# A change to a kernel

A Trainium2 kernel in raw Bass. Each change is traced through the code before it is run; then its result is given, and at the end why.

## The inputs

From the reference program:

~~~python
D_MODEL = 1024
BATCH = 1
SEQ = 256
DEPTH = 2
CHUNK = 64
N_MIXERS = 3
ALPHA = (2.0 * DEPTH) ** 0.25
BETA = (8.0 * DEPTH) ** -0.25
LN_EPS = 1e-5
RMS_EPS = 1e-6
SC_WIDTH = 3
MLA_HEADS = 8
QK_NOPE = 128
QK_ROPE = 64
V_HEAD = 128
Q_LORA = 3 * D_MODEL // 8
KV_LORA = D_MODEL // 4
ROPE_THETA = 10000.0
Q_BLOCK = 128
CONF_WIDTH = 31
D_FF = 4 * D_MODEL
N_A = len(range(0, DEPTH, N_MIXERS))
N_B = len(range(1, DEPTH, N_MIXERS))
N_C = len(range(2, DEPTH, N_MIXERS))
N_A_LAYERS = DEPTH // 2
N_B_LAYERS = DEPTH - N_A_LAYERS
EPS = 1e-6
D_RNN = D_MODEL
RG_HEADS = 4
RG_BLOCK = D_RNN // RG_HEADS
CONV_W = 4
RG_C = 8.0
HEAD_DIM = 128
N_HEADS = D_MODEL // HEAD_DIM
D_ATT = N_HEADS * HEAD_DIM
MOBA_BLOCK = 256
MOBA_TOPK = 3
Q_CHUNK = 16
NEG_INF = -1e30
_drawn_inputs = setup_inputs
def setup_inputs(seed=0):
    out = dict(first_inputs(seed))
    for name, value in second_inputs(seed + 1).items():
        if name != "x":
            out[name + "_2"] = value
    return out
def setup_inputs(seed=0):
    import zlib
    import numpy as np
    out = dict(_drawn_inputs(seed))
    spreads = {}
    factors = {'mla_g_q': 8.0,
     'mla_g_kv': 8.0,
     'mla_w_uk': 2.856,
     'norm_g_2': 8.0,
     'rg_conv_b_2': 7.553,
     'rg_b_a_2': 8.0,
     'rg_b_x_2': 8.0,
     'kv_norm_g_2': 8.0,
     'kv_mod_b_2': 8.0,
     'final_norm_g_2': 2.82}
    for name, (base, spread) in spreads.items():
        noise = np.random.default_rng([zlib.crc32(name.encode()), seed]).standard_normal(out[name].shape)
        drawn = base * np.exp(spread * noise) if base else spread * noise
        out[name] = jnp.asarray(drawn.astype(out[name].dtype))
    for name, factor in factors.items():
        out[name] = (out[name] * factor).astype(out[name].dtype)
    return out
~~~

## The kernel

This version passes the check below. Parts that the changes do not touch are left out, as marked.

~~~python
from contextlib import ExitStack
import concourse.bass as bass
import numpy as np
from concourse import mybir
F32 = mybir.dt.float32
F32R = mybir.dt.float32r
ALU = mybir.AluOpType
ACT = mybir.ActivationFunctionType
AXX = mybir.AxisListType.X
P = 128
SEQ, D, D_FF = 256, 1024, 4096
TB = SEQ // P
KT = D // P
HEADS = 8
NOPE, ROPE = 128, 64
Q_LORA, KV_LORA = 384, 256
QT, CT = Q_LORA // P, KV_LORA // P
RG_C = 8.0
ALPHA = 4.0 ** 0.25
LN_EPS, RMS_EPS = 1e-5, 1e-6
NEG_INF = -1e30
GT = 2
FFG = D_FF // (GT * P)
MXG = D // (GT * P)
SCMODS = 2
NMOD = 2 * FFG
PIECE = 2048
# ... lines 28 to 37 stand in the diff
        t.append(((phase, kind, n), cols))
    for g in range(MXG):
        for kind in "ChB":
            add("sc", kind, g)
        if 0 < g <= MXG - TAIL["sc"]:
            add("sc", "down", g - 1)
    for g in range(MXG - TAIL["sc"], MXG):
        add("sc", "down", g)
    def ff(phase):
        for g in range(FFG):
            add(phase, "up", g)
            if 0 < g <= FFG - TAIL[phase]:
                add(phase, "down", g - 1)
        for g in range(FFG - TAIL[phase], FFG):
            add(phase, "down", g)
    ff("ff0")
    add("mla", "dkv", 0)
    for n in range(2):
        add("mla", "dq", n, KT // 2 * Q_LORA)
    add("mla", "kpe", 0)
    add("mla", "uk", 0)
    add("mla", "uv", 0)
    for g in range(MXG):
        add("mla", "q", g, 2 * GT * QT * P)
    for g in range(MXG):
        add("mla", "down", g)
    ff("ff1")
    for g in range(MXG + 1):
        if g < MXG:
            add("rg", "u", g)
# ... lines 68 to 75 stand in the diff
        for g in range(MXG):
            for k in kind:
                add("mo", k, g)
    for g in range(MXG):
        add("mo", "down", g)
    return t
PIECES = piece_table()
COLS = [c for _, c in PIECES]
PI = {key: n for n, (key, _) in enumerate(PIECES)}
def carries_mod(phase, kind, g):
    if phase == "sc":
        return kind == "B" and g in (1, 2)
    return phase in ("ff0", "ff1") and (kind == "up" and g >= 2 or kind == "down" and g == FFG - 1)
def stream_table():
    t, m = [], 0
    for n, (key, _) in enumerate(PIECES):
# ... lines 92 to 97 left out
AT = {item: n for n, item in enumerate(STREAM)}
WIDTH = [COLS[n] if kind == "w" else PIECE for kind, n in STREAM]
def unit_table():
# ... lines 101 to 110 left out
    for g in range(MXG):
        t.extend(("sc", kind, g) for kind in "ChB")
    norm("ln0")
    t.extend(("ff0", g) for g in range(FFG))
    norm("ln1")
# ... lines 116 to 121 left out
    norm("ln2")
    t.extend(("ff1", g) for g in range(FFG))
# ... lines 124 to 131 left out
    t.extend([("rs2kv", 0, 0), ("rs2kv", 0, 1), ("mo", "v", 0, 0), ("rs2kv", 1, 0), ("rs2kv", 1, 1)])
# ... lines 133 to 139 left out
UN = {key: n for n, key in enumerate(UNITS)}
def down_table():
    t = []
    for phase, groups in GROUPS.items():
        t.extend((phase, g, b) for g in range(groups - TAIL[phase]) for b in range(TB))
        t.extend((phase, g, b) for b in range(TB) for g in range(groups - TAIL[phase], groups))
    return t
DN = {key: n for n, key in enumerate(down_table())}
def last_unit(phase, kind, n):
# ... lines 149 to 152 left out
    return {"kpe": ("mla", "kpe"), "uk": ("mla", "k", 3), "uv": ("mla", "v", 1, 1),
            "ax": ("rg", "x", n), "v": ("mo", "v", TB - 1, n // 2)}.get(kind, (phase, kind, n))
LAYER_NORMS = {"ln0": TB, "ln1": TB, "latent": 2, "ln2": TB, "ln3": TB}
SQUARES = {"rs1": TB, "rs2": TB, "rs3": TB}
ROOTS = {"ln0": TB, "ln1": TB, "latent": 2, "ln2": TB, "ln3": 2 * TB, "rs2": TB, "rs3": TB}
HIDDEN = {"sc": MXG, "ff0": FFG, "ff1": FFG, "rg": MXG}
SIGNALS = {
    "relu": {"ff0": FFG, "ff1": FFG},
    "hidden_high": HIDDEN,
    "hidden_low": HIDDEN,
    "y_read": {p: TB for p in GROUPS},
# ... lines 164 to 166 left out
    "x_ready": {"ln0": TB, "ln1": TB, "ln2": TB, "ln3": TB, "rg": TB, "mo": TB},
    "z_ready": {"rs1": TB, "rs2": TB},
    "xT_high": {p: 4 for p in ("init", "ln0", "ln1", "ln2", "rs1", "rs2kv", "rs2")},
    "xT_low": {p: 4 for p in ("rs1", "rs2kv", "rs2")},
# ... lines 171 to 177 left out
def nth(signal, phase, i=0):
    count = 0
    if SIGNALS[signal].get("ln3") == 2 * TB:
        phase, i = {"ln3": ("ln3", 2 * i), "rs1": ("ln3", 2 * i + 1)}.get(phase, (phase, i))
# ... lines 182 to 194 left out
MOD = {name: KT * n for n, name in enumerate(["shift0", "scale0", "gate0", "shift1", "scale1", "gate1",
                                              "kv_shift", "kv_scale"])}
def build(nc, weights, x_in, cols_in, consts_in, rows_in, out):
    with ExitStack() as ctx:
# ... lines 199 to 205 left out
        xT_h = sb("xT_h", [P, KT, SEQ], F32R)
        xT_l = sb("xT_l", [P, KT, SEQ], F32R)
# ... lines 208 to 216 left out
        hT_h = sb("hT_h", [P, HRING * GT, SEQ], F32R)
        hT_l = sb("hT_l", [P, HRING * GT, SEQ], F32R)
# ... lines 219 to 236 left out
        A0, A1, AK, HBA, HBX, C4 = (prm[:, n, :] for n in range(6))
# ... lines 238 to 248 left out
        modulation = {"rs1": (lambda kt: A0[:, kt:kt + 1], lambda kt: mcol("shift0", kt)),
                      "rs2kv": (lambda kt: AK[:, kt:kt + 1], lambda kt: mcol("kv_shift", kt)),
# ... lines 251 to 279 left out
            return bank[UN[key] % PBANKS]
        def await_product(eng, *key):
            eng.wait_ge(product, UN[key] + 1)
        def await_evacuated(eng, *key):
            eng.wait_ge(evacuated[UN[key] % PBANKS], UN[key] // PBANKS + 1)
        def evacuates(*key):
            return evacuated[UN[key] % PBANKS]
        def await_piece_used(eng, n):
            phase, kind, i = PIECES[n][0]
            if kind == "down":
                eng.wait_ge(summed, DN[phase, i, TB - 1] + 1)
            elif kind in ("dq", "dkv"):
                eng.wait_ge(latent, TB if kind == "dkv" else 2 * TB)
# ... lines 293 to 299 stand in the diff
            return xT_h, xT_l, h % (GT * HRING) if phase == "mo" else h
        area_v = area_f.rearrange("p (b n) -> p b n", b=TB)
        q_all = flat(rows).rearrange("p (h s) -> p h s", s=SEQ)
        def q_tile(phase, h):
            return q_all[:, h if phase == "mla" else h % (2 * GT), :]
        def o_gate(h):
            return q_all[:, 2 * GT + h % (2 * GT), :]
        block = ctx.enter_context(nc.Block())
        @block.sync
        def _(sp):
            def load_row(slot, which, semaphore):
                sp.dma_start(rows[:, slot, :], rows_in[which, :].partition_broadcast(P)).then_inc(semaphore, 16)
            sp.dma_start(x[:, :, :], x_in.rearrange("(b p) d -> p b d", p=P)).then_inc(x_in_done, 16)
# ... lines 313 to 315 left out
            for s, (kind, n) in enumerate(STREAM):
# ... lines 317 to 322 left out
                which = {("sc", "down", 0): 0, ("ff0", "up", 8): 1, ("ff1", "up", 0): 2, ("ff1", "up", 8): 3}.get(key)
                if which is not None:
                    if which in (1, 3):
                        sp.wait_ge(S["x_ready"], nth("x_ready", f"ln{which - 1}", TB - 1))
# ... lines 327 to 337 left out
        def _(pe):
# ... lines 339 to 357 left out
            def up(n, key, tile0=0, kts=KT, xh=xT_h, xl=xT_l):
# ... lines 359 to 370 left out
            def across(n, key, kts, width, c0=0, stride=None, xh=xT_h, xl=xT_l, blocks=range(TB)):
                dst = open_unit(*key)
                await_piece(n)
                for i, b in enumerate(blocks):
                    last = token_major(dst[:, i * width:(i + 1) * width], n, kts, width, c0, stride or width, b, xh, xl, True, True)
                last.then_inc(product, 1)
            def down(phase, g, b, th=hT_h, tl=hT_l):
                assert DN[phase, g, b] == issued[1]
                issued[1] += 1
                n = PI[phase, "down", g]
                if th is hT_h:
                    t0 = hslot(phase, g)
                    pe.wait_ge(hidden_low, nth("hidden_low", phase, g))
                else:
                    pe.wait_ge(S["o_low"], nth("o_low", phase, GT * g + GT - 1))
                    th, tl, t0 = head_tiles(phase, GT * g)
                if g == 0:
                    phases = list(GROUPS)
                    if phase != phases[0]:
                        pe.wait_ge(S["y_read"], nth("y_read", phases[phases.index(phase) - 1], b))
                await_piece(n)
                for t in range(GT):
                    first, final = g == 0 and t == 0, g == GROUPS[phase] - 1 and t == GT - 1
                    high = [w_high[:, n % RING, t * D + h * 512:t * D + (h + 1) * 512] for h in range(2)]
                    low = [w_low[:, n % RING, t * D + h * 512:t * D + (h + 1) * 512] for h in range(2)]
                    for h in range(2):
                        mm(Y[b][h][:, :], th[:, t0 + t, tok(b)], high[h], start=first, stop=False)
                        mm(Y[b][h][:, :], th[:, t0 + t, tok(b)], low[h], start=False, stop=False)
# ... lines 399 to 409 stand in the diff
            def transposes(name, src, signal=None, blocks=range(TB)):
                for b in blocks:
                    if signal:
                        pe.wait_ge(S[signal], nth(signal, name, b))
                    for q in range(2):
                        dst = open_unit(name, b, q)
                        for i in range(4):
                            kt = 4 * q + i
                            last = nc.tensor.transpose(dst[:, i * P:(i + 1) * P], src[:, b, kt * P:(kt + 1) * P], ident)
                        last.then_inc(product, 1)
            def await_xT(phase, b=TB - 1):
                if phase[:2] == "rs":
                    pe.wait_ge(S["xT_low"], nth("xT_low", phase, 2 * b + 1))
                else:
                    for q in range(2):
                        await_evacuated(pe, phase, b, q)
            def mod_sums(m):
                pe.wait_ge(mod_added, m + 1)
                if m:
                    pe.wait_ge(mod_read, m)
# ... lines 430 to 436 stand in the diff
                    up(PI[phase, "up", g], (phase, g))
# ... lines 438 to 444 stand in the diff
                    pe.wait_ge(diag_ready, 2 * layer + n + 1)
                    diag = area_f if layer == 0 else z[:, 0, :]
                    mm(dst[:, :], ones[:, :], diag[:, n * 512:(n + 1) * 512], start=True, stop=True).then_inc(product, 1)
            def scores(phase, h):
                q = q_tile(phase, h)
                for b in range(TB):
                    keys = (b + 1) * P
                    dst, mla = Y[b][h % 2], phase == "mla"
                    last = mm(dst[:, 0:keys], q[:, tok(b)], kT[:, h, 0:keys], start=True, stop=not mla)
                    if mla:
                        r = slice(ROPE * (h % 2), ROPE * (h % 2 + 1))
                        last = mm(dst[:, 0:keys], area[r, h // 2, tok(b)], area[r, 4, 0:keys], start=False, stop=True)
                    last.then_inc(S["scores"], 1)
            def values(phase, heads):
                v = z if phase == "mla" else area_v
                for h in heads:
# ... lines 461 to 463 left out
                    for i, (b, kb) in enumerate([(0, 0), (1, 0), (1, 1)]):
# ... lines 465 to 483 left out
            pe.wait_ge(consts_in_done, 16)
            pe.wait_ge(x_in_done, 16)
            transposes("init", x)
            for b in range(TB):
                for q in range(2):
                    await_evacuated(pe, "init", b, q)
            for g in range(MXG):
                if g == MXG - 1:
                    pe.wait_ge(ones_ready, 1)
                    mod_sums(0)
                for kind in "ChB":
                    up(PI["sc", kind, g], ("sc", kind, g))
# ... lines 496 to 506 stand in the diff
                await_xT("ln1", b)
                pe.wait_ge(S["y_read"], nth("y_read", "ff0", b))
                i = PI["mla", "dkv", 0]
                await_piece(i)
                token_major(Y[b][1][:, 0:KV_LORA], i, KT, KV_LORA, 0, KV_LORA, b, xT_h, xT_l, True, True).then_inc(latent, 1)
            for b in range(TB):
                for n in range(2):
                    i = PI["mla", "dq", n]
                    await_piece(i)
                    last = token_major(Y[b][0][:, 0:Q_LORA], i, KT // 2, Q_LORA, 0, Q_LORA, b, xT_h[:, 4 * n:4 * n + 4, :],
                                       xT_l[:, 4 * n:4 * n + 4, :], n == 0, n == 1)
                last.then_inc(latent, 1)
# ... lines 519 to 529 left out
            ckv = (hT_h[:, QT:QT + CT, :], hT_l[:, QT:QT + CT, :])
# ... lines 531 to 536 left out
                    last = nc.tensor.transpose(dst[:, kt * P:(kt + 1) * P], cqn[:, b, kt * P:(kt + 1) * P], ident)
                last.then_inc(product, 1)
            for b in range(TB):
                for n in range(2):
                    across(PI["mla", "uv", 0], ("mla", "v", b, n), CT, 512, n * 512, D, *ckv, blocks=[b])
            pe.wait_ge(lora_low, 3)
            def project(g):
                for i, kind in enumerate(("qn", "qp")):
                    up(PI["mla", "q", g], ("mla", kind, g), GT * i, QT, hT_h, hT_l)
            def await_q(g):
                await_evacuated(pe, "mla", "qn", g)
                pe.wait_ge(rope_ready, g + 2)
                if g == 0:
# ... lines 550 to 556 stand in the diff
            transposes("rs1", z, "z_ready")
            await_xT("rs1")
            for g in range(MXG + 1):
                if g < MXG:
                    up(PI["rg", "u", g], ("rg", "u", g))
                if g == 0:
                    gate_rows(0)
                else:
                    pe.wait_ge(uc_low, g)
# ... lines 566 to 575 stand in the diff
            def moba_values(b, n):
                dst = open_unit("mo", "v", b, n)
                for i in range(2):
                    await_piece(PI["mo", "v", 2 * n + i])
# ... lines 580 to 586 stand in the diff
            moba_values(0, 1)
            await_xT("rs2kv", 1)
            for n in range(2):
                moba_values(1, n)
            for g in range(MXG):
                up(PI["mo", "k", g], ("mo", "k", g))
            transposes("rs2", z)
            await_xT("rs2")
            def project_moba(g):
                for kind in "qg":
                    up(PI["mo", kind, g], ("mo", kind, g))
            def await_q_moba(g):
                await_evacuated(pe, "mo", "q", g)
# ... lines 600 to 604 left out
            tail("mo", xT_h, xT_l)
            assert issued == [len(UNITS), len(DN)]
        @block.gpsimd
        def _(pool):
# ... lines 609 to 640 left out
            add_accumulators(range(SCMODS))
            roots("ln0")
            add_accumulators(range(SCMODS, SCMODS + FFG - 1))
            roots("ln1")
# ... lines 645 to 647 left out
            roots("ln2")
            add_accumulators(range(SCMODS + FFG - 1, NMOD))
# ... lines 650 to 653 left out
            for b in range(TB):
                for q in range(2):
                    await_product(pool, "rs2", b, q)
# ... lines 657 to 659 left out
        def _(act):
            done = [0]
            chain = [0]
            def link(instruction):
                chain[0] += 1
                instruction.then_inc(act_chain, 1)
                act.wait_ge(act_chain, chain[0])
            def split_ahead(key, ahead=AHEAD):
                while done[0] < len(PIECES) and done[0] <= PI[key] + ahead:
                    n = done[0]
                    s = AT["w", n]
                    act.wait_ge(raw_in[s % RAW], 16 * (s // RAW + 1))
                    if n >= RING:
                        await_piece_used(act, n - RING)
                    nc.scalar.copy(w_high[:, n % RING, 0:COLS[n]], raw[:, s % RAW, 0:COLS[n]]).then_inc(w_high_ready, 1)
# ... lines 675 to 681 stand in the diff
                nc.scalar.copy(hT_h[:, t0:t0 + GT, :], src).then_inc(hidden_high, 1)
            def norm_transposed(name, blocks=range(TB)):
                for b in blocks:
                    for q in range(2):
                        await_product(act, name, b, q)
                        src = bank_of(name, b, q)[:, :].rearrange("p (t s) -> p t s", t=4)
                        nc.scalar.copy(xT_h[:, 4 * q:4 * q + 4, tok(b)], src).then_inc(S["xT_high"], 1)
            def rms_norm(name, source, b):
                act.wait_ge(S["x_ready"], nth("x_ready", source, b))
                squared = rows[:, 0, :] if (name, b) == ("rs3", 0) else z[:, b, :]
                nc.scalar.activation(squared, x[:, b, :], ACT.Square, accum_out=ssum[:, b:b + 1]).then_inc(S["squares"], 1)
                if name != "rs3":
                    act.wait_ge(S["rstd_ready"], nth("rstd_ready", name, b))
                    nc.scalar.mul(z[:, b, :], x[:, b, :], rstd[:, b:b + 1]).then_inc(S["z_ready"], 1)
            def scaled_transposed(name, b, gain, shift):
                await_product(act, name, b, 0)
# ... lines 698 to 704 left out
                for q in range(2):
                    await_evacuated(act, name, b, q)
                    nc.scalar.copy(xT_h[:, 4 * q:4 * q + 4, tok(b)], stage[:, q, :].rearrange("p (t s) -> p t s", t=4))\
                        .then_inc(S["xT_high"], 1)
            def feed_forward(phase):
                for g in range(FFG):
                    split_ahead((phase, "up", g), AHEAD if g else AHEAD - 1)
                    await_product(act, phase, g)
                    if g >= 2:
                        await_evacuated(act, phase, g - 2)
                    nc.scalar.activation(buf_a[:, g % 2, :], bank_of(phase, g)[:, :], ACT.Relu).then_inc(relu, 1)
                    await_evacuated(act, phase, g)
                    hidden_high_of(phase, g)
            def exponentials(phase, h):
                for b in range(TB):
                    keys, c = (b + 1) * P, TB * (h % 2) + b
                    act.wait_ge(S["row_max"], nth("row_max", phase, TB * h + b))
                    if h >= 2:
                        await_product(act, phase, "PT", h - 2)
                    nc.scalar.activation(buf_a[:, h % 2, b * SEQ:b * SEQ + keys], Y[b][h % 2][:, 0:keys], ACT.Exp,
                                         bias=nmx[:, c:c + 1], accum_out=rsum[:, c:c + 1]).then_inc(S["exps"], 1)
            def outputs_high(phase, heads):
                for h in heads:
                    await_product(act, phase, "PT", h)
                    if h >= 2:
                        await_product(act, phase, "O", h - 2)
                    nc.scalar.copy(buf_b[:, h % 2, 0:3 * P], bank_of(phase, "PT", h)[:, 0:3 * P])\
                        .then_inc(evacuates(phase, "PT", h), 1)
                for h in heads:
                    await_evacuated(act, phase, "O", h)
                    th, _, t = head_tiles(phase, h)
                    nc.scalar.copy(th[:, t, :], stage[:, h % 2, 0:SEQ]).then_inc(S["o_high"], 1)
# ... lines 737 to 740 left out
            for b in range(TB):
                for q in range(2):
                    await_product(act, "init", b, q)
                    src = bank_of("init", b, q)[:, :].rearrange("p (t s) -> p t s", t=4)
                    nc.scalar.copy(xT_h[:, 4 * q:4 * q + 4, tok(b)], src).then_inc(S["xT_high"], 1)
            for g in range(MXG):
                split_ahead(("sc", "C", g))
                await_product(act, "sc", "C", g)
                if g >= 2:
                    await_evacuated(act, "sc", "h", g - 2)
                nc.scalar.copy(kT_f[:, (g % 2) * 512:(g % 2 + 1) * 512], bank_of("sc", "C", g)[:, :])\
                    .then_inc(evacuates("sc", "C", g), 1)
                split_ahead(("sc", "h", g))
                split_ahead(("sc", "B", g))
                await_evacuated(act, "sc", "B", g)
                hidden_high_of("sc", g)
            split_ahead(("sc", "down", MXG - 1), 3)
            norm_transposed("ln0")
            feed_forward("ff0")
            split_ahead(("ff0", "down", FFG - 1), 2)
            norm_transposed("ln1")
            split_ahead(("mla", "dq", 1))
            await_evacuated(act, "mla", "tkv")
            nc.scalar.copy(hT_h[:, QT:QT + CT, :], stage[:, 0, :].rearrange("p (t s) -> p t s", t=CT)).then_inc(lora_high, 1)
            split_ahead(("mla", "kpe", 0))
            for n in range(4):
                await_product(act, "mla", "k", n)
# ... lines 768 to 770 left out
            for b in range(TB):
                await_evacuated(act, "mla", "tq", b)
                src = stage[:, b, 0:QT * P].rearrange("p (t s) -> p t s", t=QT)
                nc.scalar.copy(hT_h[:, 0:QT, tok(b)], src).then_inc(lora_high, 1)
            for b in range(TB):
                for n in range(2):
                    await_product(act, "mla", "v", b, n)
# ... lines 778 to 780 left out
            for g in range(MXG + 1):
# ... lines 782 to 785 left out
                if g < MXG:
                    await_product(act, "mla", "qn", g)
# ... lines 788 to 792 left out
            split_ahead(("mla", "down", MXG - 1), 2)
            norm_transposed("ln2")
            feed_forward("ff1")
            split_ahead(("ff1", "down", FFG - 1), 2)
            rms_norm("rs1", "ln3", 0)
            act.wait_ge(prm_ready, 1)
            for b in range(TB):
                scaled_transposed("rs1", b, *modulation["rs1"])
# ... lines 801 to 805 left out
            for g in range(MXG + 1):
                i = g - 1
                if g < MXG:
                    await_product(act, "rg", "u", g)
                    act.wait_ge(conv_ready, g + 1)
                    nc.scalar.copy(uT[:, :, 3:], bank_of("rg", "u", g)[:, :].rearrange("p (t s) -> p t s", t=GT))\
                        .then_inc(evacuates("rg", "u", g), 1)
                    split_ahead(("rg", "u", g))
                    act.wait_ge(conv_ready, g + 2)
                    if g:
                        await_product(act, "rg", "x", g - 1)
                    nc.scalar.copy(hT_h[:, 4:6, :], kT[:, 2 * (g % 2):2 * (g % 2) + 2, :]).then_inc(uc_high, 1)
                if g == 0:
                    act.wait_ge(S["x_ready"], nth("x_ready", "ln3", TB - 1))
                    for n in range(2):
                        await_product(act, "gate", 0, n)
                        nc.scalar.copy(rows[:, 0, n * 512:(n + 1) * 512], bank_of("gate", 0, n)[:, :]).then_inc(evacuates("gate", 0, n), 1)
# ... lines 823 to 829 stand in the diff
                            last = nc.scalar.activation(area_f[:, n * 512 + t * SEQ:n * 512 + (t + 1) * SEQ],
# ... lines 831 to 836 stand in the diff
                        c4, src = C4[:, kt:kt + 1], area_f[:, t * SEQ:(t + 1) * SEQ]
                        nc.scalar.activation(stage[:, 0, t * SEQ:(t + 1) * SEQ], src, ACT.Exp, scale=c4, bias=c4)
                        last = nc.scalar.activation(area_f[:, 1024 + t * SEQ:1024 + (t + 1) * SEQ], src, ACT.Tanh, scale=c4, bias=c4)
# ... lines 840 to 845 stand in the diff
                    if i:
                        await_evacuated(act, "rg", "g", i - 1)
# ... lines 848 to 861 stand in the diff
                        split_ahead(("mo", "v", 2 * n + 1))
                    await_product(act, "mo", "v", b, n)
                    nc.scalar.copy(area_v[:, b, n * 512:(n + 1) * 512], bank_of("mo", "v", b, n)[:, :])\
                        .then_inc(evacuates("mo", "v", b, n), 1)
            for g in range(MXG):
                split_ahead(("mo", "k", g))
                await_product(act, "mo", "k", g)
                nc.scalar.copy(kT[:, 2 * g:2 * g + 2, :], bank_of("mo", "k", g)[:, :].rearrange("p (t s) -> p t s", t=2))\
                    .then_inc(evacuates("mo", "k", g), 1)
            for b in range(TB):
                scaled_transposed("rs2", b, *modulation["rs2"])
            for n in range(2):
                await_product(act, "gate", 1, n)
                nc.scalar.copy(z[:, 1, n * 512:(n + 1) * 512], bank_of("gate", 1, n)[:, :]).then_inc(evacuates("gate", 1, n), 1)
            for g in range(MXG + 1):
# ... lines 877 to 880 left out
                if g < MXG:
                    split_ahead(("mo", "q", g))
                    await_product(act, "mo", "q", g)
# ... lines 884 to 889 left out
                    await_product(act, "mo", "g", g)
# ... lines 891 to 896 left out
            split_ahead(("mo", "down", 0))
# ... lines 898 to 901 left out
        def _(dve):
# ... lines 903 to 911 left out
            def split_ahead(key, ahead=AHEAD):
                stop = AT["w", min(PI[key] + ahead, len(PIECES) - 1)]
                while done[0] <= stop:
                    s = done[0]
                    kind, n = STREAM[s]
                    slot = raw[:, s % RAW, :]
                    if kind == "w":
                        dve.wait_ge(w_high_ready, n + 1)
                        tt(w_low[:, n % RING, 0:COLS[n]], slot[:, 0:COLS[n]], f32(w_high[:, n % RING, 0:COLS[n]]),
                           ALU.subtract).then_inc(raw_done, 1)
                    else:
                        dve.wait_ge(raw_in[s % RAW], 16 * (s // RAW + 1))
                        if n >= 2:
                            dve.wait_ge(mod_summed, n - 1)
                        accumulators = mod_acc(n)
                        first = chain[0]
                        for kt in range(KT):
                            acc, part = accumulators[:, kt % 2, :], slot[:, kt * SEQ:(kt + 1) * SEQ]
                            if kt < 2:
                                step = ts(acc, part, cs[:, kt:kt + 1], None, ALU.mult)
                            else:
                                dve.wait_ge(dve_chain, first + kt - 1)
                                step = stt(out=acc, in0=part, scalar=cs[:, kt:kt + 1], in1=acc, op0=ALU.mult, op1=ALU.add)
                            if kt < KT - 1:
                                step.then_inc(dve_chain, 1)
                                chain[0] += 1
                        step.then_inc(raw_done, 1)
                    done[0] += 1
# ... lines 940 to 942 left out
            def hidden_low_of(phase, g):
# ... lines 944 to 946 left out
                tt(hT_l[:, t0:t0 + GT, :], src, f32(hT_h[:, t0:t0 + GT, :]), ALU.subtract).then_inc(hidden_low, 1)
            def variance(parts, b):
                for i, part in enumerate(parts):
# ... lines 950 to 956 left out
            def layer_norm_sums(name, phase, b):
                dve.wait_ge(summed, DN[phase, GROUPS[phase] - 1, b] + 1)
# ... lines 959 to 965 left out
            def layer_norm_apply(name, b):
# ... lines 967 to 971 left out
                stt(out=x[:, b, :], in0=z[:, b, :], scalar=rstd[:, b:b + 1], in1=rows[:, 1, :], op0=ALU.mult, op1=ALU.add)\
                    .then_inc(S["x_ready"], 1)
            def gated_residual(phase, layer, b):
                if b == 0:
                    for n in range(2):
                        await_evacuated(dve, "gate", layer, n)
                dve.wait_ge(summed, DN[phase, GROUPS[phase] - 1, b] + 1)
                gate, product_of = (rows[:, 0, :], z[:, b, :]) if layer == 0 else (z[:, 1, :], z[:, 0, :])
                for h in range(2):
                    last = tt(product_of[:, h * 512:(h + 1) * 512], Y[b][h][:, :], gate[:, h * 512:(h + 1) * 512], ALU.mult)
                last.then_inc(S["y_read"], 1)
                dve.wait_ge(S["y_read"], nth("y_read", phase, b))
                tt(x[:, b, :], x[:, b, :], product_of, ALU.add).then_inc(S["x_ready"], 1)
                dve.wait_ge(S["x_ready"], nth("x_ready", phase, b))
            def split_transposed(name, b, gain, shift):
                await_product(dve, name, b, 1)
                for i in range(4):
                    last = ts(stage[:, 1, i * P:(i + 1) * P], bank_of(name, b, 1)[:, i * P:(i + 1) * P], gain(4 + i), shift(4 + i),
                              ALU.mult, ALU.add)
                last.then_inc(evacuates(name, b, 1), 1)
                for q in range(2):
                    dve.wait_ge(S["xT_high"], nth("xT_high", name, 2 * b + q))
                    tt(xT_l[:, 4 * q:4 * q + 4, tok(b)], stage[:, q, :].rearrange("p (t s) -> p t s", t=4),
                       f32(xT_h[:, 4 * q:4 * q + 4, tok(b)]), ALU.subtract).then_inc(S["xT_low"], 1)
                dve.wait_ge(S["xT_low"], nth("xT_low", name, 2 * b + 1))
            def low_transposed(name, b):
                for q in range(2):
                    dve.wait_ge(S["xT_high"], nth("xT_high", name, 2 * b + q))
                    tt(xT_l[:, 4 * q:4 * q + 4, tok(b)], bank_of(name, b, q)[:, :].rearrange("p (t s) -> p t s", t=4),
                       f32(xT_h[:, 4 * q:4 * q + 4, tok(b)]), ALU.subtract).then_inc(evacuates(name, b, q), 1)
# ... lines 1002 to 1007 left out
            def layer_norms(name, phase, ahead, m=None, lows=True):
                last_piece = (phase, "down", GROUPS[phase] - 1)
# ... lines 1010 to 1023 left out
            def feed_forward(phase, m0):
                for g in range(FFG):
                    split_ahead((phase, "up", g), AHEAD if g else AHEAD - 1)
                    if g >= 2:
                        read_mod(m0 + g - 2)
                    dve.wait_ge(relu, nth("relu", phase, g))
                    stt(out=buf_b[:, g % 2, :], in0=bank_of(phase, g)[:, :], scalar=0.0, in1=buf_a[:, g % 2, :],
                        op0=ALU.max, op1=ALU.mult).then_inc(evacuates(phase, g), 1)
                    hidden_low_of(phase, g)
# ... lines 1033 to 1050 left out
            def outputs_low(phase, heads):
                for h in heads:
                    await_product(dve, phase, "O", h)
# ... lines 1054 to 1059 left out
                for h in heads:
                    th, tl, t = head_tiles(phase, h)
                    dve.wait_ge(S["o_high"], nth("o_high", phase, h))
                    tt(tl[:, t, :], stage[:, h % 2, 0:SEQ], f32(th[:, t, :]), ALU.subtract).then_inc(S["o_low"], 1)
# ... lines 1064 to 1068 left out
            ts(HBA, colrange("rg_ba"), 0.5, None, ALU.mult)
            link(ts(HBX, colrange("rg_bx"), 0.5, None, ALU.mult))
# ... lines 1071 to 1085 left out
            for b in range(TB):
                for q in range(2):
                    dve.wait_ge(S["xT_high"], nth("xT_high", "init", 2 * b + q))
                    tt(xT_l[:, 4 * q:4 * q + 4, tok(b)], bank_of("init", b, q)[:, :].rearrange("p (t s) -> p t s", t=4),
                       f32(xT_h[:, 4 * q:4 * q + 4, tok(b)]), ALU.subtract).then_inc(evacuates("init", b, q), 1)
# ... lines 1091 to 1093 left out
            for g in range(MXG):
                split_ahead(("sc", "C", g))
                await_evacuated(dve, "sc", "C", g)
                await_product(dve, "sc", "h", g)
                tt(ch[:, :, 2:], bank_of("sc", "h", g)[:, :].rearrange("p (t s) -> p t s", t=GT),
                   kT_f[:, (g % 2) * 512:(g % 2 + 1) * 512].rearrange("p (t s) -> p t s", t=GT), ALU.mult)\
                    .then_inc(evacuates("sc", "h", g), 1)
                split_ahead(("sc", "h", g))
                await_evacuated(dve, "sc", "h", g)
# ... lines 1103 to 1110 left out
                split_ahead(("sc", "B", g))
                if g == MXG - 1:
                    read_mod(0)
                await_product(dve, "sc", "B", g)
                tt(buf_b[:, g % 2, :], bank_of("sc", "B", g)[:, :], area_f[:, 1024:1536], ALU.mult).then_inc(evacuates("sc", "B", g), 1)
                hidden_low_of("sc", g)
            layer_norms("ln0", "sc", 2, SCMODS - 1)
            feed_forward("ff0", SCMODS)
            layer_norms("ln1", "ff0", 1, SCMODS + FFG - 2)
            cqn = flat(buf_a)[:, 0:TB * Q_LORA].rearrange("p (b n) -> p b n", b=TB)
            ckvn = buf_b[:, 0, :].rearrange("p (b n) -> p b n", b=TB)
            for i, (normed, half, width) in enumerate(((ckvn, 1, KV_LORA), (cqn, 0, Q_LORA))):
# ... lines 1123 to 1137 left out
            def rope(n, *key):
                await_product(dve, *key)
# ... lines 1140 to 1146 left out
            await_product(dve, "mla", "tkv")
# ... lines 1148 to 1151 left out
            tt(hT_l[:, QT:QT + CT, :], stage[:, 0, :].rearrange("p (t s) -> p t s", t=CT),
               f32(hT_h[:, QT:QT + CT, :]), ALU.subtract).then_inc(lora_low, 1)
# ... lines 1154 to 1156 left out
            for b in range(TB):
                await_product(dve, "mla", "tq", b)
# ... lines 1159 to 1161 left out
            for b in range(TB):
                dve.wait_ge(lora_high, b + 2)
                tt(hT_l[:, 0:QT, tok(b)], stage[:, b, 0:QT * P].rearrange("p (t s) -> p t s", t=QT),
                   f32(hT_h[:, 0:QT, tok(b)]), ALU.subtract).then_inc(lora_low, 1)
# ... lines 1166 to 1176 left out
            layer_norms("ln2", "mla", 2)
            feed_forward("ff1", SCMODS + FFG - 1)
            layer_norms("ln3", "ff1", 1, NMOD - 1, lows=False)
            for b in range(TB):
                split_transposed("rs1", b, *modulation["rs1"])
# ... lines 1182 to 1185 left out
            for g in range(MXG + 1):
                if g < MXG:
# ... lines 1188 to 1202 left out
                    tt(hT_l[:, 4:6, :], uc, f32(hT_h[:, 4:6, :]), ALU.subtract).then_inc(uc_low, 1)
                if g:
# ... lines 1205 to 1212 left out
                    stt(out=th_x, in0=th_x, scalar=1.0, in1=uc, op0=ALU.add, op1=ALU.mult).then_inc(gated_ready, 1)
                    dve.wait_ge(gated_ready, i + 1)
                    dve.wait_ge(root_ready, i + 1)
                    link(tt(th_x, th_x, th_l, ALU.mult))
                    for t in range(GT):
                        last = nc.vector.tensor_tensor_scan(hs[:, t * SEQ:(t + 1) * SEQ], stage[:, 0, t * SEQ:(t + 1) * SEQ],
                                                            th_x[:, t * SEQ:(t + 1) * SEQ], 0.0, ALU.mult, ALU.add)
                    last.then_inc(scan_ready, 1)
                    dve.wait_ge(gate_tanh, i + 1)
                    stt(out=sg, in0=rows[:, 1, 0:512], scalar=1.0, in1=bank_of("rg", "g", i)[:, :], op0=ALU.add, op1=ALU.mult)\
                        .then_inc(evacuates("rg", "g", i), 1)
                    await_evacuated(dve, "rg", "g", i)
# ... lines 1225 to 1237 stand in the diff
            for b in range(TB):
                split_transposed("rs2", b, *modulation["rs2"])
            for g in range(MXG + 1):
                heads = (GT * g - 2, GT * g - 1)
                if g:
                    softmax("mo", heads)
                if g < MXG:
                    split_ahead(("mo", "q", g))
                    split_ahead(("mo", "g", g))
                    dve.wait_ge(gate_tanh, MXG + g + 1)
                    t0 = 2 * GT + GT * (g % 2)
                    stt(out=q_all[:, t0:t0 + GT, :], in0=stage[:, :, SEQ:], scalar=1.0,
# ... lines 1250 to 1253 left out
            split_ahead(("mo", "down", 0))
            for b in range(TB):
                gated_residual("mo", 1, b)
# ... lines 1257 to 1267 left out
def piece_of(i, phase, kind, g):
    sl = slice(g * GT * P, (g + 1) * GT * P)
    if kind == "down":
        w = {"sc": i["sc_w_out"][0], "ff0": i["ff_w2"][0], "mla": i["mla_w_o"][0], "ff1": i["ff_w2"][1],
             "rg": i["rg_w_out_2"][0], "mo": i["att_w_out_2"][0]}[phase]
        return k_major(w[sl, :], GT)
    if phase == "sc":
# ... lines 1275 to 1302 left out
    for kind, n in STREAM:
# ... lines 1304 to 1343 left out
~~~

## The check

Each version is built for the chip and then run in the instruction-level simulator with its race detector on. The run must end, and the outputs must be finite and agree with the reference within bounds. A version can fail by a data race, a semaphore race, a deadlock, NaN or inf, wrong values, a read of memory that it has not written, or a refusal by the build. The simulator fills memory that was never written with NaN and refuses most reads of bytes that still belong to an earlier tile.

## Change 1, to the kernel above

~~~diff
--- before.py
+++ after.py
@@ -28,10 +28,11 @@
 RAW = 3
 RING = 6
 AHEAD = 4
+RG_AHEAD = 6
 PBANKS = 3
 HRING = 3
 GROUPS = {"sc": MXG, "ff0": FFG, "mla": MXG, "ff1": FFG, "rg": MXG, "mo": MXG}
-TAIL = {"sc": 3, "ff0": 3, "mla": MXG, "ff1": 3, "rg": 2, "mo": MXG}
+TAIL = {"sc": 3, "ff0": 3, "mla": MXG, "ff1": 3, "rg": 3, "mo": MXG}
 def piece_table():
     t = []
     def add(phase, kind, n, cols=PIECE):
@@ -68,8 +69,8 @@
         if g:
             add("rg", "ax", g - 1, 2 * GT * 2 * P)
             add("rg", "g", g - 1)
-        if g >= 3:
-            add("rg", "down", g - 3)
+        if g == MXG - 1:
+            add("rg", "down", 0)
     for g in range(MXG - TAIL["rg"], MXG):
         add("rg", "down", g)
     for kind in ("v", "k", "qg"):
@@ -293,7 +294,9 @@
             else:
                 eng.wait_ge(product, UN[last_unit(phase, kind, i)] + 1)
         def hslot(phase, g):
-            return GT * (g % (2 if phase == "rg" else HRING))
+            if phase == "rg":
+                return GT * (g % 2) if g < MXG - 1 else 2 * GT
+            return GT * (g % HRING)
         def head_tiles(phase, h):
             if phase == "mo" and h < GT * HRING:
                 return hT_h, hT_l, h
@@ -399,11 +402,11 @@
                     for h in range(2):
                         last = mm(Y[b][h][:, :], tl[:, t0 + t, tok(b)], high[h], start=False, stop=final)
                 last.then_inc(summed, 1)
-            def tail(phase, th=hT_h, tl=hT_l, name=None, m=None):
+            def tail(phase, th=hT_h, tl=hT_l, early=None, m=None):
                 for b in range(TB):
                     for g in range(GROUPS[phase] - TAIL[phase], GROUPS[phase]):
-                        if name and b and g == GROUPS[phase] - 1:
-                            transposes(name, x, "x_ready", [0])
+                        if early and b and g == GROUPS[phase] - 1:
+                            early()
                         down(phase, g, b, th, tl)
                     if m is not None and b == 0:
                         mod_sums(m)
@@ -430,7 +433,7 @@
                 for i in range(2):
                     last = mm(mbank[:, i:i + 1], mod_acc(m)[:, 0, i * P:(i + 1) * P], ones[:, 0:1], start=True, stop=True)
                 last.then_inc(mod_summed, 1)
-            def feed_forward(phase, m0):
+            def feed_forward(phase, m0, early=None):
                 for g in range(FFG):
                     if g >= 2:
                         mod_sums(m0 + g - 2)
@@ -438,7 +441,7 @@
                     if 0 < g <= FFG - TAIL[phase]:
                         for b in range(TB):
                             down(phase, g - 1, b)
-                tail(phase, m=m0 + FFG - 2, name={"ff0": "ln1"}.get(phase))
+                tail(phase, m=m0 + FFG - 2, early=early)
             def gate_rows(layer):
                 for n in range(2):
                     dst = open_unit("gate", layer, n)
@@ -496,11 +499,11 @@
                 if 0 < g <= MXG - TAIL["sc"]:
                     for b in range(TB):
                         down("sc", g - 1, b)
-            tail("sc", name="ln0", m=SCMODS - 1)
+            tail("sc", early=lambda: transposes("ln0", x, "x_ready", [0]), m=SCMODS - 1)
             transposes("ln0", x, "x_ready", [1])
             await_xT("ln0", 0)
             await_xT("ln0")
-            feed_forward("ff0", SCMODS)
+            feed_forward("ff0", SCMODS, lambda: transposes("ln1", x, "x_ready", [0]))
             for b in range(TB):
                 if b:
                     transposes("ln1", x, "x_ready", [b])
@@ -550,7 +553,7 @@
                     for b, n in ((0, 1), (1, 0), (1, 1)):
                         await_evacuated(pe, "mla", "v", b, n)
             attention("mla", project, await_q)
-            tail("mla", xT_h, xT_l, "ln2")
+            tail("mla", xT_h, xT_l, lambda: transposes("ln2", x, "x_ready", [0]))
             transposes("ln2", x, "x_ready", [1])
             await_xT("ln2")
             feed_forward("ff1", SCMODS + FFG - 1)
@@ -566,10 +569,9 @@
                     for i, kind in enumerate("ax"):
                         up(PI["rg", "ax", g - 1], ("rg", kind, g - 1), GT * i, GT, hT_h[:, 4:6, :], hT_l[:, 4:6, :])
                     up(PI["rg", "g", g - 1], ("rg", "g", g - 1))
-                if g >= 3:
+                if g == MXG - 1:
                     for b in range(TB):
-                        down("rg", g - 3, b)
-            tail("rg")
+                        down("rg", 0, b)
             def rs2kv_transposes(b):
                 pe.wait_ge(S["z_ready"], nth("z_ready", "rs2", b))
                 transposes("rs2kv", z, blocks=[b])
@@ -580,7 +582,7 @@
                     last = token_major(dst[:, i * SEQ:(i + 1) * SEQ], PI["mo", "v", 2 * n + i], KT, 2 * P, 0, 2 * P, b,
                                        xT_h, xT_l, True, True)
                 last.then_inc(product, 1)
-            rs2kv_transposes(0)
+            tail("rg", early=lambda: rs2kv_transposes(0))
             await_xT("rs2kv", 0)
             moba_values(0, 0)
             rs2kv_transposes(1)
@@ -675,7 +677,9 @@
                     done[0] += 1
             def hidden_high_of(phase, g):
                 back = 2 if phase == "rg" else HRING
-                if g >= back:
+                if (phase, g) == ("rg", MXG - 1):
+                    await_product(act, "rg", "x", g)
+                elif g >= back:
                     act.wait_ge(summed, DN[phase, g - back, TB - 1] + 1)
                 t0 = hslot(phase, g)
                 src = buf_b[:, g % 2, :].rearrange("p (t s) -> p t s", t=GT)
@@ -823,7 +827,7 @@
                 else:
                     if i:
                         act.wait_ge(rg_hidden, i)
-                    for n, (kind, half_bias) in enumerate((("a", HBA), ("x", HBX))):
+                    def gate_tanhs(n, kind, half_bias):
                         await_product(act, "rg", kind, i)
                         for t in range(GT):
                             kt = GT * i + t
@@ -831,6 +835,7 @@
                                                         bank_of("rg", kind, i)[:, t * SEQ:(t + 1) * SEQ], ACT.Tanh,
                                                         scale=0.5, bias=half_bias[:, kt:kt + 1])
                         last.then_inc(evacuates("rg", kind, i), 1)
+                    gate_tanhs(0, "a", HBA)
                     await_evacuated(act, "rg", "a", i)
                     for t in range(GT):
                         kt = GT * i + t
@@ -840,6 +845,7 @@
                     last.then_inc(decay_ready, 1)
                     act.wait_ge(decay_ready, i + 1)
                     nc.scalar.activation(area_f[:, 1536:2048], stage[:, 0, :], ACT.Square).then_inc(square_ready, 1)
+                    gate_tanhs(1, "x", HBX)
                     act.wait_ge(ratio_ready, i + 1)
                     nc.scalar.activation(area_f[:, 1024:1536], stage[:, 1, :], ACT.Sqrt, scale=-0.25).then_inc(root_ready, 1)
                     await_product(act, "rg", "g", i)
@@ -848,14 +854,14 @@
                     nc.scalar.activation(thg, bank_of("rg", "g", i)[:, :], ACT.Tanh, scale=0.5).then_inc(gate_tanh, 1)
                     act.wait_ge(rg_hidden, i + 1)
                     hidden_high_of("rg", i)
-                    split_ahead(("rg", "g", i))
-            for g in range(MXG):
-                split_ahead(("rg", "down", g))
+                    split_ahead(("rg", "g", i), RG_AHEAD)
+            split_ahead(("rg", "down", MXG - 1), 3)
             rms_norm("rs2", "rg", 0)
             for b in range(TB):
                 scaled_transposed("rs2kv", b, *modulation["rs2kv"])
                 if b == 0:
                     rms_norm("rs2", "rg", 1)
+                    split_ahead(("rg", "down", MXG - 1), 4)
             for b in range(TB):
                 for n in range(2):
                     if b:
@@ -1225,13 +1231,14 @@
                     dve.wait_ge(scan_ready, i + 1)
                     stt(out=buf_b[:, i % 2, :], in0=hs, scalar=0.5, in1=sg, op0=ALU.mult, op1=ALU.mult).then_inc(rg_hidden, 1)
                     hidden_low_of("rg", i)
-                    split_ahead(("rg", "g", i))
-            for g in range(MXG):
-                split_ahead(("rg", "down", g))
-            for b in range(TB):
-                gated_residual("rg", 0, b)
-            for b in range(TB):
-                split_transposed("rs2kv", b, *modulation["rs2kv"])
+                    split_ahead(("rg", "g", i), RG_AHEAD)
+            split_ahead(("rg", "down", MXG - 1), 1)
+            gated_residual("rg", 0, 0)
+            split_ahead(("rg", "down", MXG - 1), 3)
+            split_transposed("rs2kv", 0, *modulation["rs2kv"])
+            gated_residual("rg", 0, 1)
+            split_ahead(("rg", "down", MXG - 1), 4)
+            split_transposed("rs2kv", 1, *modulation["rs2kv"])
             for kind in "vk":
                 for g in range(MXG):
                     split_ahead(("mo", kind, g))
~~~

### Trace

1. The hunks in diff order.
   - (a) `RG_AHEAD = 6`; `TAIL["rg"]` goes from 2 to 3.
   - (b) `piece_table`: only `("rg","down",0)` is placed inside the loop, at g == 3.
   - (c) `hslot`: rg group 3 goes to tiles 4:6 of `hT_h`/`hT_l`.
   - (d) `tail` takes a callable `early`; the sc, ff0 and mla callers are rewritten.
   - (e) PE: `down("rg",0,b)` at g == 3; `tail("rg")` moves and runs `rs2kv_transposes(0)` inside.
   - (f) `hidden_high_of`: rg group 3 waits on product `("rg","x",3)`.
   - (g) ACT: the x tanhs move behind the decay exp, tanh and Square.
   - (h) ACT and DVE weight splitting is re-timed.
   - (i) DVE: residual and `split_transposed` are interleaved by b.

2. Tables. MXG = 4, GT = 2. Numbering rg pieces from 0: u0=0, u1=1, ax0=2, g0=3, u2=4, ax1=5, g1=6, u3=7, ax2=8, g2=9, down0=10, ax3=11, g3=12, down1..3=13..15, then mo v0..v3=16..19. `down_table` gives (0,0),(0,1), then (1,0),(2,0),(3,0),(1,1),(2,1),(3,1). PE issues (0,0),(0,1) at g=3, and `tail` runs b outer and g in 1..3. Does `assert DN[phase, g, b] == issued[1]` hold? The two orders are identical.

3. `early`. It fires at b=1, g == GROUPS[phase] - 1 (g=3 for rg), where the old code tested `name and b and g == GROUPS[phase] - 1`. The sc, ff0 and mla lambdas call the same `transposes`, and ff1 and mo pass none, as `{"ff0": "ln1"}.get(phase)` gave for ff1. `rs2kv_transposes` is defined before `tail("rg", ...)`. Downs open no unit, so the unit order stays rs2kv(0,0),(0,1), v(0,0), rs2kv(1,0),(1,1), matching the printed list.

4. Hidden tiles. Groups 0,1,2,3 get tiles 0:2, 2:4, 0:2 and 4:6. Group 2 waits `summed` for DN[rg,0,1], so tiles 0:2 have been read. Could group 3 overwrite conv data in 4:6 that is still in use? Their PE readers are the a and x products of group 3, issued in that order. The Trainium skill's TensorE page says matmuls start and complete in program order, so x complete covers a, and `await_product(act, "rg", "x", g)` covers both reads of `hT_h`. The DVE read of `hT_h[:, 4:6]` for `uc_low` precedes that product through `pe.wait_ge(uc_low, g)`. The low write reads the freshly written `hT_h`; the wait inside `hidden_low_of` is in omitted lines that did not change. ACT writes no further uc after g=3. `down` reads through the same `hslot`. The tile clash closes.

5. Weight ring of 6 slots. ACT at the end of i=0 splits to 3+6=9, whose slot was piece 3; the g0 product has already been awaited. At i=1 it reaches 12, needing 4, 5, 6 used; the g1 product closes that. At i=2 it reaches 15, needing 7, 8, 9. At i=3 it reaches 18, needing 10 (`summed` past DN[rg,0,1]), x3 and g3. Does any wait circle back? At i=2 ACT waits in `hidden_high_of` for down0, and piece 10 was split by both engines at the end of i=1. Down0 needs only `hidden_low` of group 0 and the ff1 `y_read`. No circle. Downs 1 to 3 are all resident before the tail.

6. Raw buffers, three deep. ACT copying 6..9 at i=0 may need DVE to release earlier raw slots. DVE reaches its own `split_ahead(("rg", "g", i), RG_AHEAD)` after `hidden_low_of`, which depends on ACT's hidden copy, made before ACT's split. The two engines then alternate piece by piece, so neither starves.

7. End of rg. With both engines at 18, the ACT `..., 3)` and the DVE `..., 1)` and `..., 3)` calls do nothing. DVE does the residual for b=0 after DN[rg,3,0], which PE reaches with no help from the b=1 half. ACT `rms_norm("rs2","rg",0)` then gives `z_ready`. PE runs (1,1),(2,1), the transposes, then (3,1). DVE's `split_transposed("rs2kv",0)` waits the transposes and ACT's `xT_high`; ACT needs only b=0 data and DVE's evacuation of (0,1). DVE then waits DN[rg,3,1], which follows the transposes on PE. ACT's `rms_norm` for b=1 follows that x_ready.

8. Piece 19. ACT splits it after `rms_norm("rs2","rg",1)`, and it needs 13 used, that is DN[rg,1,1], already past. DVE waits for its high half after the residual for b=1, which has already signalled x_ready. PE's `moba_values(0,0)` needs only 16 and 17. PE's wait for `z_ready` of b=1 is met by ACT before ACT reaches 19. No cycle.

9. Memory under the interleave. `gated_residual("rg",0,1)` writes `z[:,1,:]`; the transposes for b=0 read `z[:,0,:]`. It reads `rows[:,0,:]`, and the rs2 `rms_norm` writes only z. DVE reads `Y[0]` while PE writes `Y[1]`, which are separate PSUM tensors. ACT's xT writes for b=0 come after product g3, the last reader of the rs1 xT. `stage[:,0]` was last read by the scan, and `act.wait_ge(rg_hidden, i + 1)` follows it. `x_ready`, `y_read` and `xT_low` still rise in b order, on DVE alone.

10. The tanh move. `gate_tanhs` binds its own `last` and uses the current `i`; it is called at once. The regions are 0:512 for a and 512:1024 for x; decay uses `area_f[:, t*SEQ...]` (0:512), 1024:1536 and 1536:2048, all disjoint from x. For i >= 1 the earlier readers of 512:1024 are covered by the retained `act.wait_ge(rg_hidden, i)`; at i=0 the earlier reader is the gate matmul, covered by `await_product(act, "gate", 0, n)`. Could ACT and DVE lock? The x tanhs stand before `act.wait_ge(ratio_ready, i + 1)` and need only PE, so even a DVE that awaits the x evacuation before making the ratio is served.

11. Could DVE read `th_x` too early? The x tanhs no longer precede `decay_ready` and `square_ready`, so a DVE wait on those alone would not cover them. The wait ahead of `stt(out=th_x, ...)` lies in omitted lines 1205 to 1212. The x tanhs still signal `evacuates("rg","x",i)`, but the deciding wait is not shown. The printed lines show no missing wait.

12. Bank semaphores. a, x and g are consecutive units on three banks, so the later x evacuation shares no semaphore with a or g of the same group. PE reopens x's bank only after its evacuation. Increments on one bank stay ordered.

13. Weighing. No cycle, overlap or order fault follows from the printed lines. The riskiest new access is the group 3 hidden write into tiles 4:6, closed by `await_product(act, "rg", "x", g)`. The remaining doubt is the unseen DVE wait on the x tanhs, which would show as a data race. The forecast is a pass.

Verdict before the run: it passes the check (chance of passing: 77 in 100).

### Result

The version passed the check.

## Why change 1 passed

A near version deadlocked:

~~~text
DeadlockException: Deadlock detected!
simulate(): machine quiescent with 15 timeline(s) still parked — deadlock:
  Core 0: DVE waits for ACT, ACT waits for DVE.
  Core 0: DVE is stuck at I-9003 (TensorTensor, kernel.py:925): w_high_ready (Sem103) is 114 and must be >= 115. ACT I-7225 (TensorCopy, kernel.py:676) would add 1, but comes 4 instructions after I-7218, where ACT is stuck; 16 more i
~~~

From that version to this one:

~~~diff
--- before.py
+++ after.py
@@ -70,6 +70,6 @@
             add("rg", "ax", g - 1, 2 * GT * 2 * P)
             add("rg", "g", g - 1)
-        if g >= 3:
-            add("rg", "down", g - 3)
+        if g == MXG - 1:
+            add("rg", "down", 0)
     for g in range(MXG - TAIL["rg"], MXG):
         add("rg", "down", g)
@@ -862,4 +862,5 @@
                 if b == 0:
                     rms_norm("rs2", "rg", 1)
+                    split_ahead(("rg", "down", MXG - 1), 4)
             for b in range(TB):
                 for n in range(2):
~~~

The easiest place to break is the handover of weight pieces between ACT and DVE after the last rg group. DVE runs `split_ahead(("rg", "down", MXG - 1), 4)` before `split_transposed("rs2kv", 1, ...)`. For each piece it waits on `w_high_ready`, which ACT raises. ACT's `scaled_transposed("rs2kv", 1, ...)` in turn waits for DVE's evacuation of the second bank. ACT must therefore copy that piece before its b = 1 transposed work. The line that does so is `split_ahead(("rg", "down", MXG - 1), 4)` after `rms_norm("rs2", "rg", 1)`.

The near version lacks that line. ACT stopped at offset 3 and would copy the next piece only later, in the mo `v` loop.

The counts agree. 94 pieces precede rg. The old table also adds `("rg", "down", 1)` twice, so the last rg down is piece 110. Offset 3 gives 114 copies; offset 4 needs 115, as in "is 114 and must be >= 115". I-7218 is likely ACT's wait for the evacuation.

The duplicate only shifts the numbers. With this version's table the last down is 109, and omitting ACT's line would leave 113 against 114 (not run). The code gives the order of the calls, and the Trainium skill's PSUM page says that the ScalarE and VectorE queues are strictly first in, first out. The message confirms the cycle.

On a chip. No chip run of this version is shown, and a pass in the simulator leaves that open.

The trace in hindsight. Step 8 decided it: ACT splits piece 19 after `rms_norm("rs2","rg",1)`, so DVE's wait for its high half is met. Its numbers hold: 15 + 4 = 19, and slot reuse needs piece 13.

Step 9 is false where it says the rs2 `rms_norm` "writes only z": it also writes `ssum[:, b:b + 1]` through `accum_out`. The pass does not depend on that.

Step 11 left open the DVE wait on the x tanhs, in left-out lines; the pass settles it for the simulator. Steps 4, 6 and 12 also lean on left-out lines: the wait in `hidden_low_of`, the loader's wait for a free raw slot (the release, `raw_done`, is printed) and `open_unit`.

To carry over. When weight splitting shared by two in-order engines is re-timed, compare how far each has split before every point where they wait on each other; the engine that makes the high half must reach the same piece first.
